# A change to a kernel

A Trainium2 kernel in Tile. Each change is traced through the code before it is run; then its result is given, and at the end why.

## The inputs

From the reference program:

~~~python
D_MODEL = 1024
BATCH = 1
SEQ = 512
DEPTH = 1
DEC_BATCH = 8
DEC_SEQ = 1
PAST_LEN = 256
PAGE_SIZE = 128
HEAD_DIM = 64
DN_HEADS = 8
NSA_HEADS = 8
NSA_KV_HEADS = 2
NSA_GROUP = NSA_HEADS // NSA_KV_HEADS
DN_WIDTH = DN_HEADS * HEAD_DIM
NSA_WIDTH = NSA_HEADS * HEAD_DIM
MIX_WIDTH = DN_WIDTH + NSA_WIDTH
CONV_WIDTH = 4
DN_CONV_DIM = 3 * DN_WIDTH
DN_CHUNK = 64
CMP_BLOCK = 64
SEL_BLOCK = 64
TOP_N = 16
N_LOCAL_BLOCKS = 2
WINDOW = 512
CMP_HIDDEN = 128
Q_BLOCK = 128
NSA_KV_KINDS = 6
MEM_LEN = 256
MEM_HEADS = 4
MEM_HEAD_DIM = D_MODEL // MEM_HEADS
D_FF = 4 * D_MODEL
RMS_EPS = 1e-6
FORCE_SCORE = 1e3
NEG_INF = -1e30
ATTN_SCALE = HEAD_DIM ** -0.5
OFF_DN_QKV = 0
OFF_DN_Z = OFF_DN_QKV + DN_CONV_DIM
OFF_DN_B = OFF_DN_Z + DN_WIDTH
OFF_DN_A = OFF_DN_B + DN_HEADS
OFF_NSA_Q = OFF_DN_A + DN_HEADS
OFF_NSA_KV = OFF_NSA_Q + NSA_WIDTH
OFF_NSA_G = OFF_NSA_KV + NSA_KV_KINDS * NSA_KV_HEADS * HEAD_DIM
IN_COLS = OFF_NSA_G + 3 * NSA_HEADS
~~~

The reference program's inputs, by name, type and shape:

~~~text
x_prompt: float32 [1, 512, 1024]
x_sample: float32 [8, 1, 1024]
mem_prompt: float32 [1, 256, 1024]
cache_nsa_kv: float32 [1, 20, 128, 4, 2, 64]
cache_win_kv: float32 [1, 8, 256, 2, 2, 64]
cache_mem_kv: float32 [1, 8, 256, 2, 4, 256]
state_dn_conv: float32 [1, 8, 3, 1536]
state_dn_rec: float32 [1, 8, 8, 64, 64]
page_table: int32 [8, 2]
ln_mix: float32 [1, 1024]
w_in: float32 [1, 1024, 3368]
dn_conv_w: float32 [1, 4, 1536]
dn_a_log: float32 [1, 8]
dn_dt_bias: float32 [1, 8]
dn_norm: float32 [1, 64]
cmp_pe: float32 [1, 2, 64, 64]
cmp_w1: float32 [1, 2, 4096, 128]
cmp_b1: float32 [1, 2, 128]
cmp_w2: float32 [1, 2, 128, 64]
w_out: float32 [1, 1024, 1024]
ln_mem: float32 [1, 1024]
ln_memkv: float32 [1, 1024]
w_mem_q: float32 [1, 1024, 1024]
w_mem_kv: float32 [1, 1024, 2048]
w_mem_o: float32 [1, 1024, 1024]
ln_ffn: float32 [1, 1024]
w_up: float32 [1, 1024, 4096]
w_down: float32 [1, 4096, 1024]
ln_final: float32 [1024]
~~~

## The kernel

This version passes the check below. Parts that the changes do not touch are left out, as marked.

~~~python
from contextlib import ExitStack
import numpy as np
import concourse.bass as bass
from concourse import mybir
F32 = mybir.dt.float32
F32R = mybir.dt.float32r
BF16 = mybir.dt.bfloat16
I32 = mybir.dt.int32
# ... lines 9 to 14 stand in the diff
NB = 8
HN = (256, 264)
EPS = 1e-6
NEG = -1e30
C_ID, C_TRI, C_SUF, C_BLK, C_CAU, C_I64, C_CMPM, C_CMPA, C_HB, C_XB, C_XC, C_PP = (
    0, 128, 256, 384, 512, 640, 768, 800, 832, 840, 848, 880)
C_COLS = 881
def constants():
    c = np.zeros((128, C_COLS), np.float32)
    p = np.arange(128)[:, None]
    f = np.arange(128)[None, :]
    c[:, C_ID:C_ID + 128] = p == f
    c[:, C_TRI:C_TRI + 128] = p <= f
    c[:, C_SUF:C_SUF + 128] = p > f
    c[:, C_BLK:C_BLK + 128] = p // 64 == f // 64
    c[:, C_CAU:C_CAU + 128] = np.where(f <= p, 0.0, NEG)
    c[:, C_I64:C_I64 + 64] = p % 64 == f[:, :64]
    q = p + 128 * np.arange(4)[None, :]
    ok = (64 * (np.arange(8) + 1) - 1)[None, None, :] <= q[:, :, None]
    c[:, C_CMPM:C_CMPM + 32] = ok.reshape(128, 32)
    c[:, C_CMPA:C_CMPA + 32] = np.where(ok, 0.0, NEG).reshape(128, 32)
    c[:64, C_HB:C_HB + 8] = p[:64] // 8 == np.arange(8)[None, :]
    c[:64, C_XB:C_XB + 8] = np.where(p[:64] // 8 == np.arange(8)[None, :], 0.0, NEG)
    c[:64, C_XC:C_XC + 32] = np.where(p[:64] // 8 == np.arange(32)[None, :] // 4, 0.0, NEG)
    c[:, C_PP] = np.arange(128)
    return c
def dims(c0, n=128):
    return list(range(c0, c0 + n))
def nsa_heads():
    order = []
    for r in range(4):
        order += [r, r + 4]
    return order
def win_columns():
    q0, k0, v0, z0, kv0 = 0, 512, 1024, 1536, 2576
    tiles = []
    for nm, base in (("k", k0), ("q", q0), ("v", v0)):
        tiles += [(f"{nm}{j}", dims(base + 128 * j)) for j in range(4)]
# ... lines 53 to 64 left out
def layout(i):
# ... lines 66 to 68 left out
    def panels(w):
# ... lines 70 to 72 left out
    xp, xs = a["x_prompt"][0], a["x_sample"][:, 0]
    o["xa"] = fm(xp[:256])
    o["xb"] = fm(np.concatenate([xp[256:], xs], 0))
    o["xm"] = fm(a["mem_prompt"][0])
    w = a["w_in"][0]
    o["w_in"] = np.stack([panels(w[:, c])[0, 0] for _, c in win_columns()])
# ... lines 79 to 83 left out
    o["w_out"] = panels(wo[rows])[0]
    o["w_mq"] = panels(a["w_mem_q"][0])[0]
    o["w_mo"] = panels(a["w_mem_o"][0])[0]
    o["w_mk"] = panels(a["w_mem_kv"][0][:, :1024])[0]
    o["w_mv"] = a["w_mem_kv"][0][:, 1024:].reshape(4, 2, 128, 2, 512).transpose(3, 0, 2, 1, 4)
    o["w_up"] = panels(a["w_up"][0])[0]
    o["w_dn"] = panels(a["w_down"][0])
# ... lines 91 to 112 left out
    mem = a["cache_mem_kv"][0]
    o["mkt"] = mem[:, :, 0].reshape(8, 256, 4, 2, 128).transpose(0, 4, 2, 3, 1).reshape(8, 128, 8, 256)
    o["mv"] = mem[:, :, 1].reshape(8, 2, 128, 1024).transpose(0, 2, 1, 3)
# ... lines 116 to 122 left out
def unlayout(r):
# ... lines 124 to 126 left out
    mk = r["mk_o"].reshape(128, 4, 2, 256).transpose(3, 1, 2, 0).reshape(256, 1, 4, 256)
    mv = r["mv_o"].reshape(256, 1, 4, 256)
# ... lines 129 to 131 left out
    out = (
        y[:512].reshape(1, 512, 1024), y[512:].reshape(8, 1, 1024),
        kv[:512, :4].reshape(1, 1, 512, 4, 2, 64), kv[:512, 4:].reshape(1, 1, 512, 2, 2, 64),
        np.concatenate([mk, mv], 1).reshape(1, 1, 256, 2, 4, 256),
        cv[:3].reshape(1, 1, 3, 1536), rp,
        kv[512:, :4].reshape(1, 8, 1, 4, 2, 64), win_s,
        np.concatenate([cs, cv[3:].reshape(8, 1, 1536)], 1).reshape(1, 8, 3, 1536),
        r["rec_s"].transpose(2, 1, 0, 3).reshape(1, 8, 8, 64, 64),
    )
    return tuple(np.ascontiguousarray(x) for x in out)
class Build:
    def __init__(self, tc, I, O, dbg=None):
        self.tc, self.nc, self.I, self.O, self.dbg = tc, tc.nc, I, O, dbg
        self.flip = 0
    def debug(self, name, ap):
        if self.dbg is not None:
            self.dbg(name, ap)
    def mm(self, out, lhsT, rhs, start=True, stop=True):
        self.nc.tensor.matmul(out, lhsT, rhs, start=start, stop=stop, skip_group_check=True)
    def copy(self, out, in_):
        self.flip ^= 1
        if self.flip:
            self.nc.scalar.copy(out, in_)
        else:
            self.nc.vector.tensor_copy(out, in_)
    def transpose(self, out, in_):
        k = in_.shape[0]
        self.nc.tensor.transpose(out, in_, self.ident[:k, :k])
    def psum(self, tag):
        t = self.ps.tile([128, 512], F32, tag=tag, name=f"ps_{tag}", bufs=1 if tag in "ot" else 2)
        return t
    def split(self, hi, lo, x):
        self.nc.scalar.copy(hi, x)
        self.nc.vector.tensor_tensor(lo, x, hi.bitcast(F32), op=ALU.subtract)
    def panel(self, src):
        n = src.shape[-1]
        shape = [128, 8, n] if n <= 128 else [128, 2, n]
        raw = self.wp.tile(shape, F32, tag="raw", name="wraw", bufs=2)
        hi = self.wp.tile(shape, F32R, tag="whi", name="whi", bufs=2)
        lo = self.wp.tile(shape, F32R, tag="wlo", name="wlo", bufs=2)
        self.nc.sync.dma_start(raw[:], src)
        self.split(hi[:], lo[:], raw[:])
        return hi, lo
    def mm3(self, out, ahi, alo, bhi, blo, start, stop):
# ... lines 176 to 198 stand in the diff
        if c == 0:
            nc.scalar.activation(acc[:, :n], x, AF.Square)
            return
        sq = self.tp.tile([128, 264], F32, tag="sq", name="sq", bufs=2)
        nc.scalar.activation(sq[:, :n], x, AF.Square)
        eng.tensor_tensor(acc[:, :n], acc[:, :n], sq[:, :n], op=ALU.add)
    def rstd(self, acc, n, tag="t"):
        nc = self.nc
        ps = self.psum(tag)
        self.mm(ps[:, :n], self.ones[:], acc[:, :n])
        r = self.tp.tile([128, 264], F32, tag="rstd", name="rstd", bufs=2)
        nc.scalar.activation(r[:, :n], ps[:, :n], AF.Ln, bias=self.eps[:, 0:1], scale=1.0 / D)
        nc.scalar.activation(r[:, :n], r[:, :n], AF.Exp, scale=-0.5)
        return r
    def normed(self, x, n, r, gain, hi, lo):
        nc = self.nc
        for c in range(8):
            y = self.tp.tile([128, 264], F32, tag="xn", name="xn", bufs=3)
            xc = x[c // 4][:, c % 4, :] if isinstance(x, list) else x[:, c, :]
            nc.vector.scalar_tensor_tensor(y[:, :n], xc, self.small[:, S_GAIN + 8 * gain + c:S_GAIN + 8 * gain + c + 1],
                                           r[:, :n], op0=ALU.mult, op1=ALU.mult)
            self.split(hi[:, c, :], lo[:, c, :], y[:, :n])
    def xhl(self, h):
        n = HN[h]
        return (self.xnp.tile([128, 8, n], F32R, tag=f"xh{h}", name=f"xh{h}"),
                self.xnp.tile([128, 8, n], F32R, tag=f"xl{h}", name=f"xl{h}"))
    def run(self):
        tc, nc, I = self.tc, self.nc, self.I
        with ExitStack() as es:
            pool = lambda **k: es.enter_context(tc.tile_pool(**k))
            self.cp = pool(name="cp", bufs=1)
            self.xp = pool(name="xp", bufs=1)
            self.xnp = pool(name="xnp", bufs=1)
            self.wp = pool(name="wp", bufs=3)
            self.tp = pool(name="tp", bufs=2)
            self.ps = pool(name="ps", bufs=2, space=bass.MemoryType.PSUM)
            self.dp = pool(name="dp", bufs=1, space=bass.MemoryType.DRAM)
            self.setup()
            self.mixers()
            self.rest()
    def setup(self):
        nc, I, cp = self.nc, self.I, self.cp
# ... lines 241 to 243 left out
        for c in range(0, 8, 2):
            nc.sync.dma_start(self.xh[0][:, c:c + 2, :], I["xa"][:, c:c + 2, :])
        small = self.small = cp.tile([128, S_COLS], F32, name="small")
        nc.sync.dma_start(small[:], I["small"])
        for c in range(0, 8, 4):
            nc.sync.dma_start(self.xh[1][:, c:c + 4, :], I["xb"][:, c:c + 4, :])
        cst = self.cst = cp.tile([128, C_COLS], F32, name="cst")
        nc.sync.dma_start(cst[:], I["consts"])
# ... lines 252 to 261 left out
        self.xn = []
        for h in range(2):
            n = HN[h]
# ... lines 265 to 268 left out
            hl = self.xhl(h)
            self.normed(self.xh[h], n, r, 0, *hl)
            self.xn.append(hl)
    def mixers(self):
        tc, nc, I, O = self.tc, self.nc, self.I, self.O
        with ExitStack() as es:
# ... lines 275 to 279 left out
            names = [n for n, _ in tiles]
            panels = [I["w_in"][j] for j in range(len(tiles))]
# ... lines 282 to 286 left out
            self.vnew = {b: self.mp.tile([8, 128], F32, name=f"vn{b}") for b in ("s", "w")}
            def done(j, h, ps):
                n = names[j]
                if n == "bag":
                    self.bag(h, ps)
                elif n in ("ck", "cv"):
                    self.cmp_tile("ck cv".split().index(n), h, ps)
                elif n[0] in "kqv" and n[1].isdigit():
                    self.dn_tile(n[0], int(n[1]), h, ps)
                elif n[0] == "z":
                    self.z_tile(int(n[1]), h, ps)
                elif n[:2] == "nq":
                    r = int(n[2])
                    t0 = 256 * h
                    nc.scalar.activation(self.nq[:, r, t0:t0 + HN[h]], ps, AF.Copy, scale=0.125)
                else:
                    self.kv_tile(n, h, ps)
            names.append("bag")
            panels.append(I["w_bag"])
            def run(*tiles, group=1):
                self.gemm_pairs([panels[names.index(t)] for t in tiles], self.xn, lambda j, h, ps: done(names.index(tiles[j]), h, ps), group)
            run("bag", "k0", group=2)
            run("k1")
            self.dn_decay()
            run("ck", "cv")
            run("k2", "k3")
            self.cmp_hidden(0)
            self.cmp_blocks(1)
            run("q0", "q1")
            run("q2", "q3")
            self.dn_mats()
            self.dn_solve()
            self.cmp_hidden(1)
            run("v0", "v1")
            run("v2", "v3")
            run("sk", "wk")
            run("sv", "wv")
            self.dn_samples()
# ... lines 325 to 355 stand in the diff
        nc.sync.dma_start(pg[:], I["page_table"])
        self.idx = mp.tile([128, 16], I32, name="idx")
        nc.vector.tensor_scalar(self.idx[:], pg[:], 128.0, self.cst[:, C_PP:C_PP + 1], op0=ALU.mult, op1=ALU.add)
        self.w2 = mp.tile([128, 2, 64], F32, name="w2")
        nc.sync.dma_start(self.w2[:], I["w2"])
    def gather(self, out, k, off):
        self.nc.gpsimd.indirect_dma_start(
            out=out, out_offset=None, in_=self.I["pages"],
            in_offset=bass.IndirectOffsetOnAxis(ap=self.idx[:, k:k + 1], axis=0), element_offset=off)
    def cmp_tile(self, kind, h, ps):
        t0 = 256 * h
        if h == 0:
            self.kvt = getattr(self, "kvt", {})
            self.kvt[kind] = self.ap.tile([128, 520], F32, tag="kv", name="kv")
        self.copy(self.kvt[kind][:, t0:t0 + HN[h]], ps)
        if h:
            self.nc.gpsimd.dma_start(self.O["kvp"][kind], self.kvt[kind][:])
            if kind == 0:
                self.cmp_blocks(0)
    def cmp_blocks(self, kind):
        nc = self.nc
        kv = self.kvt[kind]
        G = self.G = self.xp.tile([128, 81, 32], F32, tag="x", name="G")
        src = kv[:, 0:512].rearrange("p (b k r) -> p b k r", b=8, r=2)
        for g in range(2):
            for par in range(2):
                self.copy(G[64 * par:64 * par + 64, 8 * g:8 * g + 8, :], src[64 * g:64 * g + 64, :, :, par])
        nc.gpsimd.dma_start(G[:, 16, :], self.I["pe"][kind])
        for k in range(16):
            self.gather(G[:, 17 + 4 * k:21 + 4 * k, :].rearrange("p a b -> p (a b)"), k, 128 * kind)
    def cmp_hidden(self, kind):
        nc, mp, ap, G = self.nc, self.mp, self.ap, self.G
        ps1 = self.psum("o")
        for q in range(4):
            w = self.wp.tile([128, 8, 128], F32, tag="raw", name="w1", bufs=2)
            nc.sync.dma_start(w[:], self.I["w1"][kind, q])
            for p in range(8):
                self.mm(ps1[:, 0:81], w[:, p, :], G[:, :, 8 * q + p], start=q + p == 0, stop=q + p == 10)
# ... lines 394 to 423 left out
    def kv_tile(self, n, h, ps):
# ... lines 425 to 434 left out
        self.copy(dst[:, t0:t0 + HN[h]], ps)
# ... lines 436 to 438 left out
        if n[1] == "v":
# ... lines 440 to 442 left out
            self.copy(self.nv[br][:].rearrange("p c f -> p (c f)"), pt[:])
            pt = self.psum("t")
            self.transpose(pt[0:8, 0:128], dst[:, 512:520])
            self.copy(self.vnew[br][:], pt[0:8, 0:128])
# ... lines 447 to 463 left out
    def bag(self, h, ps):
# ... lines 465 to 468 left out
        self.copy(bt[:, 256 * h:256 * h + HN[h]], ps)
# ... lines 470 to 495 left out
        self.be = mp.tile([128, 2, 32], F32, name="be")
# ... lines 497 to 518 left out
    def dn_tile(self, kind, j, h, ps):
        nc, ap, sm = self.nc, self.ap, self.small
        ct = {"q": 0, "k": 4, "v": 8}[kind] + j
        if h == 0:
# ... lines 523 to 525 left out
            nc.scalar.copy(pre[:, 3:259], ps)
            return
        pre = self.pre.pop(ct)
        nc.scalar.copy(pre[:, 259:515], ps[:, 0:256])
        nc.scalar.copy(self.cv[:, ct, 3:11], ps[:, 256:264])
# ... lines 531 to 542 left out
        else:
# ... lines 544 to 549 left out
            for i in range(2):
                dst = self.qk[i][:, :, "qk".index(kind), 128 * j:128 * j + 128]
# ... lines 552 to 560 left out
        if kind == "v":
            self.copy(self.vt[:, :, 128 * j:128 * j + 128], pt)
# ... lines 563 to 578 left out
    def dn_mats(self):
        nc, ap, P = self.nc, self.ap, self.P
        self.aqd = self.dp.tile([4, 128, 8, 128], F32, name="aqd")
        for c in range(4):
            AQ = ap.tile([128, 8, 128], F32, tag=("nb", "Xs")[c % 2], name="AQ", bufs=1)
# ... lines 584 to 599 left out
    def dn_solve(self):
        nc, ap = self.nc, self.ap
        P = self.P[:].rearrange("p c h i -> p (c h) i")
        nb = ap.tile([128, 32, 32], F32, tag="nb", name="nb", bufs=1)
        X = ap.tile([128, 32, 32], F32, tag="Xs", name="Xs", bufs=1)
        blk = [slice(32 * b, 32 * b + 32) for b in range(4)]
        for s in blk:
            nc.vector.transpose(nb[s], P[s, :, s].rearrange("p c i -> p i c"))
# ... lines 608 to 610 left out
        for j in range(31):
# ... lines 612 to 614 left out
            nc.gpsimd.tensor_tensor(tv, nb[:, j + 1:32, j].unsqueeze(2).to_broadcast([128, n, m]),
# ... lines 616 to 620 left out
    def dn_double(self):
# ... lines 622 to 624 left out
        XB = ap.tile([128, 32, 32], F32, tag="nb", name="XB", bufs=1)
        for s in blk[:3]:
            nc.vector.transpose(XB[s].rearrange("p c j -> p j c"), X[s].rearrange("p i j -> p j i"))
        Y = ap.tile([64, 32, 32], F32, tag="Xs", name="Y", bufs=1)
        nc.scalar.copy(Y[0:32], XB[0:32])
        for k0 in (0, 16):
            for lo in (0, 64):
# ... lines 632 to 634 left out
                a, b = slice(lo, lo + 32), slice(lo + 32, lo + 64)
                for k in range(16):
                    self.mm(p[b, k, :], P[a, k0 + k, b], XB[a, k0 + k, :])
                self.copy(ts[b], p[b])
                for k in range(16):
                    self.mm(u[a, k, :], ts[b, k, :], P[b, k0 + k, b])
                    if lo == 0:
                        self.mm(u[b, k, :], P[b, k0 + k, b], ts[b, k, :])
                nc.vector.tensor_scalar(P[a, k0:k0 + 16, b], u[a], -1.0, None, op0=ALU.mult)
                if lo == 0:
                    nc.vector.tensor_scalar(Y[b, k0:k0 + 16, :], u[b], -1.0, None, op0=ALU.mult)
                yield
        for k1 in (0, 8, 16, 24):
# ... lines 648 to 654 left out
            self.copy(ts[64:128], p[64:128])
# ... lines 656 to 658 left out
            yield
# ... lines 660 to 669 left out
    def dn_chain(self):
# ... lines 671 to 676 left out
        def state(c):
            rr = self.vt[:, c, :]
            if c:
# ... lines 680 to 692 left out
                yield
            pv = self.psum("m")
            for h in range(8):
                self.mm(pv[:, 64 * h:64 * h + 64], self.P[:, c, h, :], rr[:, 64 * h:64 * h + 64])
            v = vn[c] = ap.tile([128, 512], F32, tag="acc", name="cvn")
            nc.vector.tensor_tensor(h8(v[:]), h8(pv[:]), bc(self.sg[:, c, 0:8]), op=ALU.mult)
# ... lines 699 to 701 left out
            yield
# ... lines 703 to 714 left out
        def output(c):
            AQ = ap.tile([128, 8, 128], F32, tag="nb", name="cAQ", bufs=1)
# ... lines 717 to 723 left out
            else:
                nc.scalar.copy(o[:], po[:])
# ... lines 726 to 733 left out
        yield from state(0)
        yield
        for c in range(1, 4):
            for i, _ in enumerate(state(c)):
                if c > 1:
                    (norm, keep)[i](c - 2)
                yield
            output(c - 1)
            yield
        norm(2)
        yield
        keep(2)
        output(3)
        yield
        norm(3)
        yield
# ... lines 750 to 753 left out
    def mixed(self):
        for h in range(2):
            hi, lo = self.xs[h]
            for j in range(4):
                self.split(hi[:, 4 + j, 0:256], lo[:, 4 + j, 0:256], self.nq[:, j, 256 * h:256 * h + 256])
            for c in (2 * h, 2 * h + 1):
                t = slice(128 * (c % 2), 128 * (c % 2) + 128)
                self.split(hi[:, 0:4, t], lo[:, 0:4, t], self.kt[:, c, :].rearrange("p (a t) -> p a t", a=4))
            if h:
                self.split(hi[:, 0:4, 256:264], lo[:, 0:4, 256:264], self.osm[:])
                self.split(hi[:, 4:8, 256:264], lo[:, 4:8, 256:264], self.nqs[:])
    def z_tile(self, j, h, ps):
        nc = self.nc
        n = HN[h]
# ... lines 768 to 772 left out
        nc.vector.tensor_tensor(s, ps, s, op=ALU.mult)
        if h:
            nc.vector.tensor_copy(self.zs[:, j, :], s[:, 256:264])
    def dn_gate(self):
        for j in range(4):
            o = self.kt[:, :, 128 * j:128 * j + 128]
            self.nc.gpsimd.tensor_tensor(o, o, self.pre.pop(("z", j))[:, 0:512].rearrange("p (c t) -> p c t", c=4), op=ALU.mult)
    def dn_samples(self):
        nc, ap, mp, sm = self.nc, self.ap, self.mp, self.small
        st = ap.tile([128, 12, 3, 8], F32, tag="DT", name="cs")
        nc.sync.dma_start(st[:], self.I["cs"])
# ... lines 784 to 815 left out
    def dn_state(self):
        nc, ap, mp = self.nc, self.ap, self.mp
        q, k, v, kb, dec = self.sample
        nc.sync.dma_start(self.vt[:], self.I["rec"].rearrange("p c b v -> p c (b v)"))
        po = mp.tile([128, 32], F32, name="so")
        i64 = self.cst[:, C_I64:C_I64 + 64].unsqueeze(1).to_broadcast([128, 8, 64])
        for c in range(4):
            R = self.vt[:, c, :].rearrange("p (b v) -> p b v", b=8)
            b8 = slice(8 * c, 8 * c + 8)
            bc = lambda x: x[:, b8].unsqueeze(2).to_broadcast([128, 8, 64])
            t1 = ap.tile([128, 8, 64], F32, tag="DT", name="st1")
            t2 = ap.tile([128, 8, 64], F32, tag="DT", name="st2")
            nc.gpsimd.tensor_tensor(t1[:], R, bc(kb), op=ALU.mult)
            nc.vector.tensor_tensor(t2[:], i64, bc(v), op=ALU.mult)
            nc.vector.tensor_tensor(t1[:], t1[:], t2[:], op=ALU.add)
            ps = self.psum("m")
            self.mm(ps[:], self.cst[:, C_BLK:C_BLK + 128], t1[:].rearrange("p b v -> p (b v)"))
            nc.gpsimd.tensor_tensor(R, R, bc(dec), op=ALU.mult)
            nc.vector.tensor_tensor(t2[:], ps[:].rearrange("p (b v) -> p b v", b=8), bc(k), op=ALU.mult)
            nc.vector.tensor_tensor(R, R, t2[:], op=ALU.add)
            ps = self.psum("m")
            for b in range(8):
                for e in range(2):
                    r = slice(64 * e, 64 * e + 64)
                    self.mm(ps[r, b:b + 1], R[r, b, :], q[r, 8 * c + b:8 * c + b + 1])
            nc.vector.tensor_copy(po[:, b8], ps[:, 0:8])
        nc.gpsimd.dma_start(self.O["rec_s"].rearrange("p c b v -> p c (b v)"), self.vt[:])
        t = mp.tile([128, 32], F32, name="sot")
        nc.vector.tensor_tensor(t[:], po[:], po[:], op=ALU.mult)
        ps = self.psum("m")
        self.mm(ps[:, 0:32], self.cst[:, C_BLK:C_BLK + 128], t[:])
        nc.scalar.activation(t[:], ps[:, 0:32], AF.Ln, bias=self.eps[:, 0:1], scale=1.0 / 64)
        nc.scalar.activation(t[:], t[:], AF.Exp, scale=-0.5)
        nc.vector.tensor_tensor(po[:], po[:], t[:], op=ALU.mult)
        self.osm = mp.tile([128, 4, 8], F32, name="osm")
        nc.vector.scalar_tensor_tensor(self.osm[:].rearrange("p c b -> p (c b)"), po[:], self.small[:, S_DNN:S_DNN + 1],
                                       self.zs[:].rearrange("p c b -> p (c b)"), op0=ALU.mult, op1=ALU.mult)
    def nsa_cmp_prompt(self):
        nc, ap, mp = self.nc, self.ap, self.mp
        ps = self.psum("m")
        for qi in range(4):
            for r in range(4):
                self.mm(ps[:, 64 * qi + 16 * r:64 * qi + 16 * r + 16], self.nq[:, r, 128 * qi:128 * qi + 128], self.kcz[:])
        s = ap.tile([128, 4, 8, 8], F32, tag="sgm", name="cs")
        m = ap.tile([128, 4, 8], F32, tag="cm", name="cm", bufs=1)
        sv = s[:].rearrange("p q h n -> p (q h) n")
        mv = m[:].rearrange("p q h -> p (q h)")
        bc = lambda o: self.cst[:, o:o + 32].rearrange("p (q n) -> p q n", q=4).unsqueeze(2).to_broadcast([128, 4, 8, 8])
        mb = mv.unsqueeze(2).to_broadcast([128, 32, 8])
        nc.vector.tensor_tensor(s[:], ps[:, 0:256].rearrange("p (q h n) -> p q h n", q=4, h=8), bc(C_CMPA), op=ALU.add)
        nc.vector.tensor_reduce(mv, sv, axis=AX.X, op=ALU.max)
        nc.vector.tensor_tensor(sv, sv, mb, op=ALU.subtract)
        nc.scalar.activation(sv, sv, AF.Exp)
        nc.vector.tensor_tensor(s[:], s[:], bc(C_CMPM), op=ALU.mult)
        nc.vector.tensor_reduce(mv, sv, axis=AX.X, op=ALU.add)
        nc.vector.tensor_scalar(mv, mv, 1e-30, None, op0=ALU.max)
        nc.vector.reciprocal(mv, mv)
        nc.vector.tensor_tensor(m[:], m[:], self.sg[:, :, 16:40:3], op=ALU.mult)
        nc.vector.tensor_tensor(sv, sv, mb, op=ALU.mult)
        pt = self.psum("m")
        for qi in range(4):
            self.transpose(pt[0:64, 128 * qi:128 * qi + 128], s[:, qi].rearrange("p h n -> p (h n)"))
        self.pc = mp.tile([64, 512], F32, name="pc")
        self.copy(self.pc[:], pt[0:64, :])
    def nsa_prompt(self):
        nc, ap, mp = self.nc, self.ap, self.mp
        lo_ = slice(0, 64)
        up_ = slice(64, 128)
        kp = {}
        kpt = self.xp.tile([128, 2, 2, 2, 512], F32R, tag="x", name="kp")
        for x, br in enumerate("sw"):
            for g in range(2):
                t = kp[br, g] = kpt[:, x, g]
                src = self.nk[br][64 * g:64 * g + 64, 0:512]
                for rows in (lo_, up_):
                    nc.scalar.copy(t[rows, 0, :], src)
                for rows in (lo_, up_):
                    nc.vector.tensor_tensor(t[rows, 1, :], src, t[64 * g:64 * g + 64, 0, :].bitcast(F32), op=ALU.subtract)
        po = self.psum("o")
        units = [(r, qi, x, g) for r in range(4) for qi in range(4) for x in range(2) for g in range(2)]
# ... lines 896 to 902 stand in the diff
                src = self.nq[rows, r, 0:512]
                nc.scalar.copy(qpt[rows, g, :], src)
                nc.vector.tensor_tensor(qpt[oth, g, :], src, qpt[rows, g, :].bitcast(F32), op=ALU.subtract)
        def scores(u):
            r, qi, x, g = units[u]
            q = slice(128 * qi, 128 * qi + 128)
            n = 128 * (qi + 1)
            k = kp["sw"[x], g]
            s[u] = self.psum("s")
            self.mm(s[u][:, 0:n], qp[r, g][:, q], k[:, 0, 0:n], True, False)
            self.mm(s[u][:, 0:n], qp[r, g][:, q], k[:, 1, 0:n], False, False)
            self.mm(s[u][:, n - 128:n], self.idb[:], self.caub[:], False, True)
        def weights(u):
            r, qi, x, g = units[u]
            n = 128 * (qi + 1)
            if g == 0:
                m[u // 2] = ap.tile([128, 6], F32, tag="am", name="am", bufs=4)
            mu, su = m[u // 2], s.pop(u)
            p[u] = ap.tile([128, 512], F32, tag="np", name="np")
            nc.vector.tensor_reduce(mu[:, g:g + 1], su[:, 0:n], axis=AX.X, op=ALU.max, negate=True)
            nc.scalar.activation(p[u][:, 0:n], su[:, 0:n], AF.Exp, bias=mu[:, g:g + 1], accum_out=mu[:, 2 + g:3 + g])
        def turn(u):
            n = 128 * (units[u][1] + 1)
            pt, pu = self.psum("t"), p.pop(u)
            for j in range(0, n, 128):
                self.transpose(pt[:, j:j + 128], pu[:, j:j + 128])
            t[u] = ap.tile([128, 512], F32, tag="nt", name="nt")
            (nc.vector.tensor_copy if u % 4 == 3 else nc.scalar.copy)(t[u][:, 0:n], pt[:, 0:n])
        def values(u):
            r, qi, x, g = units[u]
            k = 128 * ((u // 2) % 4) + 64 * g
            rows = slice(64 * g, 64 * g + 64)
            tu = t.pop(u)
            for j in range(qi + 1):
                self.mm(po[:, k:k + 64], tu[:, 128 * j:128 * j + 128], self.nv["sw"[x]][:, j, rows], j == 0, j == qi)
        def add(u):
            r, qi, x, _ = units[u]
            mu = m.pop(u // 2)
            c = 16 + 6 * r + 1 + x
            nc.vector.reciprocal(mu[:, 4:6], mu[:, 2:4])
            nc.vector.tensor_tensor(mu[:, 4:6], mu[:, 4:6], self.sg[:, qi, c:c + 4:3], op=ALU.mult)
            for g in range(2):
                k = 128 * ((u // 2) % 4) + 64 * g
                nc.vector.scalar_tensor_tensor(acc[r][:, qi, g], po[:, k:k + 64], mu[:, 4 + g:5 + g], acc[r][:, qi, g],
                                               op0=ALU.mult, op1=ALU.add)
        def compressed(r):
            acc[r] = ap.tile([128, 4, 2, 64], F32, tag="st", name="nacc", bufs=1)
            pt = self.psum("t")
            for qi in range(4):
                self.mm(pt[:, 128 * qi:128 * qi + 128], self.pc[:, 128 * qi:128 * qi + 128], self.vcz[:, 2 * r:2 * r + 2, :])
            nc.scalar.copy(acc[r][:].rearrange("p q g d -> p (q g d)"), pt[:])
        def finish(r):
            pt = self.psum("t")
            for qi in range(4):
                self.transpose(pt[:, 128 * qi:128 * qi + 128], acc[r][:, qi].rearrange("p g d -> p (g d)"))
            nc.scalar.copy(self.nq[:, r, 0:512], pt[:])
        queries(0)
        compressed(0)
# ... lines 961 to 966 stand in the diff
                values(i - 1)
            if 0 <= i + 1 < n_u:
                weights(i + 1)
            if i - 1 >= 0 and (i - 1) % 2:
                add(i - 1)
                if (i - 1) % 16 == 15:
                    r = (i - 1) // 16
# ... lines 974 to 981 stand in the diff
        kts, vvs = [], []
        for x in range(2):
            kts.append(self.qk[x][:].rearrange("p c x (b t) -> p (c x b) t", t=256))
            vvs.append([self.P[:, 2 * x + i].rearrange("p (a b) t -> p a b t", b=2) for i in range(2)])
        for b in range(8):
            for p in range(2):
                self.gather(kts[0][:, b, 128 * p:128 * p + 128], 2 * b + p, 256)
        for b in range(8):
            for p in range(2):
                self.gather(vvs[0][b // 4][:, b % 4, p, :], 2 * b + p, 384)
        yield
        nc.gpsimd.dma_start(kts[1], self.I["wkt"])
        for i in range(2):
            nc.gpsimd.dma_start(vvs[1][i], self.I["wv"][:, 4 * i:4 * i + 4])
        nc.sync.dma_start(self.O["win_s"], self.I["win"][:, 1:256, :])
        qz = ap.tile([128, 8, 64], F32, tag="sgm", name="qz")
        qa = mp.tile([128, 8, 8], F32, name="qa")
        nc.gpsimd.memset(qz[:].rearrange("p a b -> p (a b)"), 0.0)
        nc.gpsimd.memset(qa[:].rearrange("p a b -> p (a b)"), 0.0)
        for g in range(2):
            rows = slice(64 * g, 64 * g + 64)
            src = self.nq[rows, :, 512:520].rearrange("p r b -> p b r")
            nc.vector.tensor_copy(qa[rows, :, g:8:2], src)
            for b in range(8):
                nc.vector.tensor_copy(qz[rows, b, 8 * b + g:8 * b + 8:2], self.nq[rows, :, 512 + b])
        gate = mp.tile([64, 3], F32, name="gate")
        nc.gpsimd.dma_start(gate[:], self.gsd[:].rearrange("b (h x) -> (b h) x", x=3))
        qaf = qa[:].rearrange("p b h -> p (b h)")
        cm = mp.tile([32, 64], F32, name="ncmp")
        big = mp.tile([128, 2, 64], F32, name="nbig")
        new = mp.tile([8, 64], F32, name="nnew")
        self.nqs = mp.tile([128, 4, 8], F32, name="nqs")
        def softmax(e, x):
            m = ap.tile([64, 2], F32, tag="nm", name="nm", bufs=3)
            nc.vector.tensor_reduce(m[:, 0:1], e, axis=AX.X, op=ALU.max, negate=True)
            nc.scalar.activation(e, e, AF.Exp, bias=m[:, 0:1], accum_out=m[:, 1:2])
            nc.vector.reciprocal(m[:, 1:2], m[:, 1:2])
            nc.vector.tensor_scalar(e, e, m[:, 1:2], gate[:, x:x + 1], op0=ALU.mult, op1=ALU.mult)
# ... lines 1020 to 1038 left out
        yield
        for x, br in enumerate("sw"):
# ... lines 1041 to 1046 left out
            nc.scalar.copy(e[:, 0:256], s[0:64, 0:256])
# ... lines 1048 to 1061 left out
            yield
    def residual(self, xh, acc, c, h, ps):
        self.nc.vector.tensor_tensor(xh[:, c, :], xh[:, c, :], ps, op=ALU.add)
        self.ssq(acc, c, xh[:, c, :], HN[h])
    def rest(self):
        tc, nc, I, O = self.tc, self.nc, self.I, self.O
        X = self.xp.tile([128, 8, 520], F32, tag="x", name="x2")
        self.xh = [X[:, :, 0:256], X[:, :, 256:520]]
        nc.sync.dma_start(self.xh[0], I["xa"])
        nc.sync.dma_start(self.xh[1], I["xb"])
        with ExitStack() as es:
# ... lines 1073 to 1075 left out
            accs = [self.tp.tile([128, 264], F32, tag="ssq", name="ssq") for _ in range(2)]
            self.gemm_pairs([I["w_out"][j] for j in range(8)], self.xs,
                            lambda j, h, ps: self.residual(self.xh[h], accs[h], j, h, ps))
            xs = self.next_norm(accs, 2)
            self.qm = self.mp.tile([128, 8, 520], F32, name="qm")
            self.mem_load()
            def put(j, h, ps):
                nc.scalar.activation(self.qm[:, j, 256 * h:256 * h + HN[h]], ps, AF.Copy, scale=1.0 / 16)
            self.gemm_pairs([I["w_mq"][j] for j in range(8)], xs, put)
            xs = [self.xhl(h) for h in range(2)]
            self.mem_samples(xs)
            accs = [self.tp.tile([128, 264], F32, tag="ssq", name="ssq") for _ in range(2)]
            self.gemm_pairs([I["w_mo"][j] for j in range(8)], xs,
                            lambda j, h, ps: self.residual(self.xh[h], accs[h], j, h, ps))
            xs = self.next_norm(accs, 3)
        with ExitStack() as es:
            pool = lambda **k: es.enter_context(tc.tile_pool(**k))
            self.ap = pool(name="ap3", bufs=2, reuse_waits="tile")
            for q in range(4):
                hs = [(self.ap.tile([128, 8, HN[h]], F32R, tag=f"hh{h}", name=f"hh{h}"),
                       self.ap.tile([128, 8, HN[h]], F32R, tag=f"hl{h}", name=f"hl{h}")) for h in range(2)]
                def up(j, h, ps):
                    n = HN[h]
# ... lines 1099 to 1102 left out
                    self.split(hs[h][0][:, j, :], hs[h][1][:, j, :], s[:, :n])
                self.gemm_pairs([I["w_up"][8 * q + j] for j in range(8)], xs, up)
                if q < 3:
                    dn = lambda j, h, ps: nc.vector.tensor_tensor(self.xh[h][:, j, :], self.xh[h][:, j, :], ps, op=ALU.add)
                else:
                    accs = [self.tp.tile([128, 264], F32, tag="ssq", name="ssq") for _ in range(2)]
                    dn = lambda j, h, ps: self.residual(self.xh[h], accs[h], j, h, ps)
                self.gemm_pairs([I["w_dn"][q, j] for j in range(8)], hs, dn)
            for h in range(2):
                n = HN[h]
                r = self.rstd(accs[h], n)
                for c in range(8):
                    y = self.tp.tile([128, 264], F32, tag="xn", name="y", bufs=3)
                    g = S_GAIN + 32 + c
                    nc.vector.scalar_tensor_tensor(y[:, :n], self.xh[h][:, c, :], self.small[:, g:g + 1], r[:, :n], op0=ALU.mult, op1=ALU.mult)
                    nc.sync.dma_start(O["yb" if h else "ya"][:, c, :], y[:, :n])
    def next_norm(self, accs, gain):
        out = []
        for h in range(2):
            r = self.rstd(accs[h], HN[h])
            hl = self.xhl(h)
            self.normed(self.xh[h], HN[h], r, gain, *hl)
            out.append(hl)
        return out
    def mem_kv(self):
        nc, ap, mp, I = self.nc, self.ap, self.mp, self.I
        xm = [self.wp.tile([128, 4, 256], F32, tag="raw", name="xm", bufs=2) for i in range(2)]
        acc = self.tp.tile([128, 264], F32, tag="ssq", name="ssqm")
        for i in range(2):
            nc.sync.dma_start(xm[i][:], I["xm"][:, 4 * i:4 * i + 4])
        for c in range(8):
            self.ssq(acc, c, xm[c // 4][:, c % 4, :], 256)
        r = self.rstd(acc, 256, "g")
        hi, lo = (self.xnp.tile([128, 8, 256], F32R, tag=t, name="xm") for t in ("xh0", "xl0"))
        self.normed(xm, 256, r, 1, hi, lo)
        yield
        self.mkd = self.dp.tile([128, 8, 256], F32, name="mkd")
        self.mvd = self.dp.tile([256, 1024], F32, name="mvd")
# ... lines 1141 to 1149 stand in the diff
            pv = [self.psum("g"), self.psum("g")]
            for k4 in range(4):
                whi, wlo = self.panel(I["w_mv"][p, k4])
                for m in range(2):
                    ms = slice(128 * m, 128 * m + 128)
# ... lines 1155 to 1165 stand in the diff
        self.mK = []
        for b in range(8):
            t = self.ap.tile([128, 8, 256], F32, tag="mK", name="mK", bufs=4)
            self.nc.sync.dma_start(t[:], self.I["mkt"][b])
            self.mK.append(t)
    def mem_head(self, xs, h):
        nc, ap = self.nc, self.ap
        kr = ap.tile([128, 2, 256], F32, tag="mkr", name="mkr")
        vr = ap.tile([128, 2, 256], F32, tag="mvr", name="mvr")
        nc.sync.dma_start(kr[:], self.mkd[:, 2 * h:2 * h + 2, :])
        nc.sync.dma_start(vr[:], self.mvd[:, 256 * h:256 * h + 256].rearrange("(m p) f -> p m f", p=128))
        k = [ap.tile([128, 2, 256], F32R, tag=f"mk{i}", name=f"mk{i}") for i in range(2)]
        v = [ap.tile([128, 2, 256], F32R, tag=f"mv{i}", name=f"mv{i}") for i in range(2)]
        self.split(k[0][:], k[1][:], kr[:])
        self.split(v[0][:], v[1][:], vr[:])
        for h2 in range(2):
            q = [ap.tile([128, 2, 256], F32R, tag=f"mq{i}", name=f"mq{i}") for i in range(2)]
            self.split(q[0][:], q[1][:], self.qm[:, 2 * h:2 * h + 2, 256 * h2:256 * h2 + 256])
            pT = [ap.tile([128, 2, 256], F32R, tag=f"mp{i}", name=f"mp{i}") for i in range(2)]
            pt = self.psum("t")
            for i in range(2):
                qs = slice(128 * i, 128 * i + 128)
                s = self.psum("s")
                for d in range(2):
                    self.mm3(s[:, 0:256], q[0][:, d, qs], q[1][:, d, qs], k[0][:, d, :], k[1][:, d, :], d == 0, d == 1)
                m = ap.tile([128, 2], F32, tag="mm", name="mmx", bufs=4)
                nc.vector.tensor_reduce(m[:, 0:1], s[:, 0:256], axis=AX.X, op=ALU.max, negate=True)
                p = ap.tile([128, 256], F32, tag="mpp", name="mpp")
                nc.scalar.activation(p[:], s[:, 0:256], AF.Exp, bias=m[:, 0:1], accum_out=m[:, 1:2])
                nc.vector.reciprocal(m[:, 1:2], m[:, 1:2])
                nc.vector.tensor_scalar(p[:], p[:], m[:, 1:2], None, op0=ALU.mult)
                for mt in range(2):
                    self.transpose(pt[:, 256 * mt + 128 * i:256 * mt + 128 * i + 128], p[:, 128 * mt:128 * mt + 128])
            self.split(pT[0][:].rearrange("p a b -> p (a b)"), pT[1][:].rearrange("p a b -> p (a b)"), pt[:])
            for d in range(2):
                fs = slice(128 * d, 128 * d + 128)
                po = self.psum("om"[d])
                for mt in range(2):
                    self.mm3(po[:, 0:256], v[0][:, mt, fs], v[1][:, mt, fs], pT[0][:, mt, :], pT[1][:, mt, :], mt == 0, mt == 1)
                self.split(xs[h2][0][:, 2 * h + d, 0:256], xs[h2][1][:, 2 * h + d, 0:256], po[:, 0:256])
    def mem_samples(self, xs):
# ... lines 1207 to 1214 left out
        self.mem_head(xs, 0)
# ... lines 1216 to 1221 left out
        for b in range(8):
            t = ap.tile([128, 2, 1024], F32, tag="mK", name="mV", bufs=4)
            nc.sync.dma_start(t[:], self.I["mv"][b])
# ... lines 1225 to 1238 left out
        for b4 in range(2):
            self.mem_head(xs, 1 + b4)
# ... lines 1241 to 1245 left out
            for f in range(2):
                self.copy(os_[b4][:, 512 * f:512 * f + 512], po[f][:])
        self.mem_head(xs, 3)
        for h in range(4):
# ... lines 1250 to 1255 left out
            self.split(xs[1][0][:, 2 * h:2 * h + 2, 256:264], xs[1][1][:, 2 * h:2 * h + 2, 256:264], v)
def kernel(**inputs):
    import concourse.bacc as bacc
    import concourse.tile as tile
    from concourse.bass_utils import run_bass_kernel_spmd
    arrays = layout(inputs)
    nc = bacc.Bacc("TRN2", target_bir_lowering=False, num_devices=1)
    I = {n: nc.dram_tensor(f"in_{n}", a.shape, mybir.dt.from_np(a.dtype), kind="ExternalInput").ap() for n, a in arrays.items()}
    O = {n: nc.dram_tensor(f"out_{n}", s, F32, kind="ExternalOutput").ap() for n, s in OUTS.items()}
    with tile.TileContext(nc, **TILE) as tc:
        Build(tc, I, O).run()
    r = run_bass_kernel_spmd(nc, [{f"in_{n}": a for n, a in arrays.items()}], core_ids=[0])
    return unlayout({n: r.results[0][f"out_{n}"] for n in OUTS})
~~~

## The check

Each version is built for the chip and then run in the instruction-level simulator with its race detector on. The run must end, and the outputs must be finite and agree with the reference within bounds. A version can fail by a data race, a semaphore race, a deadlock, NaN or inf, wrong values, a read of memory that it has not written, or a refusal by the build. The simulator fills memory that was never written with NaN and refuses most reads of bytes that still belong to an earlier tile. Tile gives a tile its slot at its first write; tiles of one tag take their slots in the order in which the code first writes them, while other ready work may be reordered; a deadlock over slots is found when the kernel is built.

## Change 1, to the kernel above

~~~diff
--- before.py
+++ after.py
@@ -9,6 +9,7 @@
 AF = mybir.ActivationFunctionType
 ALU = mybir.AluOpType
 AX = mybir.AxisListType
+MANUAL = {mybir.EngineType.PE}
 TILE = dict(schedule_with_timeline_sim=True)
 D = 1024
 T = 512
@@ -176,23 +177,27 @@
         self.mm(out, ahi, bhi, start=start, stop=False)
         self.mm(out, ahi, blo, start=False, stop=False)
         self.mm(out, alo, bhi, start=False, stop=stop)
-    def gemm(self, w, x, n, k0=8):
+    def gemm(self, w, x, n, done):
         hi, lo = w
         ps = self.psum("g")
         m = hi.shape[2]
         for k in range(8):
             self.mm3(ps[:m, :n], hi[:, k, :], lo[:, k, :], x[0][:, k, :], x[1][:, k, :], k == 0, k == 7)
-        return ps[:m, :n]
-    def gemm_pairs(self, panels, xs, done, group=1):
+            if k == 7:
+                done(ps[:m, :n])
+            if k % 2:
+                yield
+    def gemm_group(self, panels, xs, done):
+        ws = [self.panel(p) for p in panels]
+        for h in range(2):
+            for j, w in enumerate(ws):
+                yield from self.gemm(w, xs[h], HN[h], lambda ps: done(j, h, ps))
+    def gemms(self, panels, xs, done, group=1):
         for i in range(0, len(panels), group):
-            for _ in self.gemm_group(panels, range(i, min(i + group, len(panels))), xs, done):
-                pass
-    def gemm_group(self, panels, js, xs, done):
-        ws = [(j, self.panel(panels[j])) for j in js]
-        for h in range(2):
-            for j, w in ws:
-                done(j, h, self.gemm(w, xs[h], HN[h]))
-                yield
+            yield from self.gemm_group(panels[i:i + group], xs, lambda j, h, ps: done(i + j, h, ps))
+    def gemm_pairs(self, *args, **kw):
+        for _ in self.gemms(*args, **kw):
+            pass
     def ssq(self, acc, c, x, n, eng=None):
         nc = self.nc
         eng = eng or nc.gpsimd
@@ -325,31 +330,35 @@
             run("nq0", "nq1")
             run("nq2", "nq3")
             self.nsa_cmp_prompt()
-            z = ((j, t) for t in range(4) for j in self.gemm_group(panels, [names.index(f"z{t}")], self.xn, done))
+            z = self.gemms([panels[names.index(f"z{j}")] for j in range(4)], self.xn, self.z_tile)
+            with tc.manual_schedule(engines=MANUAL):
+                self.woven(z)
+            self.xs = [self.xhl(h) for h in range(2)]
+            self.mixed()
+    def woven(self, z):
             for _ in self.dn_double():
-                next(z, None)
+                for _ in range(4):
+                    next(z, None)
             for _ in z:
                 pass
             chain, nsa, mem, samples = self.dn_chain(), self.nsa_prompt(), self.mem_kv(), self.nsa_samples()
-            for i, _ in enumerate(chain):
-                for _ in range(3):
-                    next(nsa)
+            n = 0
+            for i, _ in enumerate(nsa):
                 next(mem, None)
-                if i == 7:
-                    next(samples)
-            self.dn_gate()
-            self.dn_state()
-            next(samples)
-            for i, _ in enumerate(nsa):
                 if i % 2:
-                    next(mem, None)
-                if i == 12:
+                    n += 1
+                    if n == 8:
+                        next(samples)
+                    if next(chain, 0) == 0 and n < 100:
+                        n = 100
+                        self.dn_gate()
+                        self.dn_state()
+                        next(samples)
+                if i % 2 and n == 104:
                     next(samples)
             for _ in mem:
                 pass
             next(samples)
-            self.xs = [self.xhl(h) for h in range(2)]
-            self.mixed()
     def load_pages(self):
         nc, I, mp = self.nc, self.I, self.mp
         pg = mp.tile([128, 16], I32, name="pg")
@@ -896,7 +905,7 @@
         n_u = len(units)
         qp, acc, m, s, p, t = {}, {}, {}, {}, {}, {}
         def queries(r):
-            qpt = ap.tile([128, 2, 512], F32R, tag=("Xs", "nb")[r % 2], name="qp", bufs=1)
+            qpt = ap.tile([128, 2, 512], F32R, tag="Xs", name="qp", bufs=1)
             for g in range(2):
                 qp[r, g] = qpt[:, g]
                 rows, oth = (lo_, up_) if g == 0 else (up_, lo_)
@@ -961,6 +970,8 @@
         for i in range(-2, n_u + 2):
             if 0 <= i + 2 < n_u:
                 scores(i + 2)
+                if i + 3 in (16, 32, 48):
+                    queries((i + 3) // 16)
             if 0 <= i < n_u:
                 turn(i)
             if 0 <= i - 1 < n_u:
@@ -974,8 +985,6 @@
                     finish(r)
                     if r < 3:
                         compressed(r + 1)
-            if i % 16 == 8 and i < 48:
-                queries(i // 16 + 1)
             yield
     def nsa_samples(self):
         nc, ap, mp = self.nc, self.ap, self.mp
@@ -1141,9 +1150,7 @@
         mk = self.xnp.tile([128, 8, 256], F32, tag="xh1", name="mk")
         mv = self.xnp.tile([128, 2, 1024], F32, tag="xl1", name="mv")
         for j in range(8):
-            ps = self.gemm(self.panel(I["w_mk"][j]), (hi, lo), 256)
-            self.copy(mk[:, j, :], ps)
-            yield
+            yield from self.gemm(self.panel(I["w_mk"][j]), (hi, lo), 256, lambda ps: self.copy(mk[:, j, :], ps))
         for o in (self.mkd[:], self.O["mk_o"]):
             nc.gpsimd.dma_start(o, mk[:])
         for p in range(2):
@@ -1155,11 +1162,9 @@
                     for k in range(2):
                         kk = 2 * k4 + k
                         self.mm3(pv[m][:], hi[:, kk, ms], lo[:, kk, ms], whi[:, k, :], wlo[:, k, :], kk == 0, kk == 7)
-                if k4 < 3:
-                    yield
-            for m in range(2):
-                self.copy(mv[:, m, 512 * p:512 * p + 512], pv[m][:])
-            yield
+                        if kk == 7:
+                            self.copy(mv[:, m, 512 * p:512 * p + 512], pv[m][:])
+                        yield
         for o in (self.mvd[:], self.O["mv_o"]):
             nc.gpsimd.dma_start(o.rearrange("(m p) f -> p m f", p=128), mv[:])
     def mem_load(self):
~~~

### Trace

1. The diff in order.
- `MANUAL` names the PE engine.
- `gemm` becomes a generator that calls `done` at `k == 7` and yields after odd `k`. `gemm_group`, `gemms` and `gemm_pairs` are rebuilt with relative indices. PSUM tag "g" and tags raw/whi/wlo are involved.
- `mixers` moves the weave into `woven` under `tc.manual_schedule`, with new counters for chain, mem and samples.
- `qp` uses only SBUF tag "Xs", and `queries` is called from a new place.
- `mem_kv` yields inside matmul groups on "g".

2. Indices and late binding. `gemms` passes `lambda j, h, ps: done(i + j, h, ps)`, and `gemm_group` passes `lambda ps: done(j, h, ps)`. Are `i`, `j`, `h` still current at the call? `done` runs inside the current `gemm`, before `yield from` returns. For run("bag","k0", group=2): i=0, j=0,1, h=0 then 1, giving `tiles[0]`, `tiles[1]`. For eight panels with group 1, i=7, j=0 gives 7. For z, `self.z_tile` receives 0..3, as `int(n[1])` did. In `mem_kv`, `mk[:, j, :]` is copied before j advances. Names resolve.

3. Inside `gemm`, at k=7 the third `mm3` matmul has stop, then `done(ps[:m, :n])`, then the yield. Reads follow the whole accumulation in program order. Yields fall at k=1,3,5,7: four per gemm.

4. dn_double with z. Yields are 2×2 from `k0`/`lo` and 4 from `k1`, so 8. Each takes four `next(z)`, exactly one gemm. z holds 4 panels × 2 halves × 4 = 32 yields, and 8×4 = 32. A "g" accumulation is therefore never left open when dn_double resumes, whatever PSUM tags its unprinted lines take. `for _ in z` then finishes the generator.

5. qp on one slot. Tag "Xs" has `bufs=1`. Y from dn_double is earlier and that generator is exhausted first. `queries(0)` is before the loop. At i=13, `scores(15)` is issued and then `i + 3 == 16` calls `queries(1)`; unit 15 is the last with r=0. At i=14, `scores(16)` reads `qp[1, g]`. Likewise i=29 and i=45 for r=2 and 3. The old qp has no later reader, so the new one waits only for issued matmuls. Does `finish` overwrite `nq[:, r]` before `queries(r)` reads it? `finish(0)` is at i=16, touching r=0; `queries(3)` is at i=45, before `finish(3)`. Sound.

6. Why "nb" matters with PE fixed. `output(c)` takes cAQ on "nb", `bufs=1`. Had qp for r=1 still occupied it, an earlier chain matmul would wait on later score matmuls. With qp off "nb", each cAQ follows XB or another cAQ whose matmuls are earlier in PE order. No cycle there.

7. Other slots held across a yield in PE order.
- "s": at a yield only `s[i+2]` lives, since `weights(i+1)` pops the older; two slots.
- "t": `turn` copies out within its step; `finish` and `compressed` are also complete within a step.
- "o": `po` lives over all of nsa, as its only printed user here.
- "m": `pv` and dn_state's `ps` are consumed in their own step.
- "g": mem holds one bank per w_mk gemm, then both `pv` banks.

PSUM totals 1+1+2+2+2 = 8 banks, unchanged.

8. mem trips. First yield after `normed`; 8×4 = 32 from `w_mk`; 2×4×2×2 = 32 from the value part: 65. nsa yields for range(-2, 66): 68, so mem ends within it. For p=0, m=0, k4=3, k=1 gives kk=7 and the copy of `pv[0]`; m=1 follows. p=1 then takes new "g" tiles whose predecessors have all their uses issued. whi/wlo have two slots and one live panel. The groups use separate banks, and the Trainium skill says that the first matmul's flag clears bits only in its own 2 KiB bank, so interleaving does not disturb sums.

9. Could samples need "g" while `pv` holds both? Its third step falls at n=104. Its score PSUM tags stand in lines 1020 to 1061, left out; no verdict can rest on them.

10. Chain counts. `state(0)` yields once, then a bare yield: 2. c=1: state 3,4, `output(0)` 5. c=2: 6,7, `output(1)` 8. c=3: 9,10, `output(2)` 11. Then 12, 13, 14, plus whatever 750 to 753 hold. `next(chain, 0)` gives None while alive and 0 at the end. With 14 yields, trip 15 sets n=100 and runs `dn_gate`, `dn_state`, samples step 2. Trips 16 to 19 reach 104: step 3. There are 34 odd trips, so that is reached; the final `next(samples)` is step 4, and samples has four yields. `n < 100` prevents a second `dn_gate`. All match.

11. The first samples step is earlier than before. Formerly it came after chain yield 8; now `if n == 8: next(samples)` stands before the eighth `next(chain, 0)`, so seven yields are done and `output(1)` is not. The gather writes `kts[0]`, which is all of `qk[0]` (chunks 0 and 1), and `P[:, 0]`, `P[:, 1]`. Does anything later read them? `self.P[:, c, h, :]` is read in `state(c)`; those reads of states 0, 1 and 2 are issued, and state 3 reads `P[:, 3]`. For `qk[0]`, the remaining chunk-1 step to check is `output(1)`. Its printed lines allocate cAQ, and `else: nc.scalar.copy(o[:], po[:])` for one branch suggests that the other branch adds a separately made term. Lines 717 to 723 are left out. `state(2)`, which comes after chunk 1's state, has already run up to its last yield, so a query-times-state product for chunk 1 would most naturally have been formed in `state(1)`. No printed line shows a late read of `qk[0]`.

12. Second step writes. It fills `qk[1]` and `P[:, 2:4]` after chain exhaustion, and `dn_state` loads `vt` after the last `state`. `self.xs` and `mixed` come after mem, whose mk and mv on xh1/xl1 are then stored. No conflict.

13. Operands. No new operand shapes arise; the copies from PSUM are on ScalarE or VectorE, and slices stay within 512 columns.

14. Weighing. No printed line gives a certain fault. The riskiest new access is the gather into `qk[0]` one chain step before `output(1)`. On the printed lines the chunk-0 and chunk-1 readers of `P` close it for P, while for `qk[0]` only the unseen lines could reopen it, as wrong values. Second is a PE-order cycle over slots, closed for "Xs" and "nb" by `tag="Xs"` with `queries` after the last `scores` of each r. The forecast is a pass.

Verdict before the run: it passes the check (chance of passing: 68 in 100).

### Result

The version passed the check.

## Why change 1 passed

A near version deadlocked:

~~~text
DeadlockException: Deadlock detected!
Tile x2_5438 (needed by I-5439, InstDMACopy from kernel.py::1079) is waiting for a slot of tag 'x' of pool 'xp' (bufs=1); all of that tag's slots are held by kp_3104.
Tile cAQ_3797 (needed by I-3798, InstDMACopy from kernel.py::726) is waiting for a slot of tag 'nb' of pool 'ap' (bufs=1); all of that tag's slots are held by qp_3506.
Tile whi_4006 (needed by I-4009, InstTensorCopy from kernel.py::165) is waiting for a slot of tag 'whi' (without tag= or offset=, a tile's tag is its name) of pool 'wp' (bufs=2); all of that tag's slots are held by whi_3607, whi_3859.
[cut]
~~~

From that version to this one:

~~~diff
--- before.py
+++ after.py
@@ -906,5 +906,5 @@
         qp, acc, m, s, p, t = {}, {}, {}, {}, {}, {}
         def queries(r):
-            qpt = ap.tile([128, 2, 512], F32R, tag=("Xs", "nb")[r % 2], name="qp", bufs=1)
+            qpt = ap.tile([128, 2, 512], F32R, tag="Xs", name="qp", bufs=1)
             for g in range(2):
                 qp[r, g] = qpt[:, g]
@@ -971,4 +971,6 @@
             if 0 <= i + 2 < n_u:
                 scores(i + 2)
+                if i + 3 in (16, 32, 48):
+                    queries((i + 3) // 16)
             if 0 <= i < n_u:
                 turn(i)
@@ -984,6 +986,4 @@
                     if r < 3:
                         compressed(r + 1)
-            if i % 16 == 8 and i < 48:
-                queries(i // 16 + 1)
             yield
     def nsa_samples(self):
~~~

PE order is fixed inside `tc.manual_schedule(engines=MANUAL)`, so a PE instruction cannot overtake one waiting for a slot. The easiest break was the one-slot "nb" tag, which cAQ in `output(c)` also uses.

The near version took `qp` for odd r from "nb", in `queries` at `i % 16 == 8`. `queries(1)` ran at i=8. Its last reader is `scores(31)`, issued at i=29. `output(1)` precedes the eighth chain yield, reached on the eighth odd trip after nsa body i=13, so its matmuls stand in PE order before `scores(16)` at i=14. They need cAQ, cAQ needs the qp slot, and that slot is freed only by later scores: a cycle. The message names this pair: `cAQ_3797` waits on "nb", held by `qp_3506`. That the chunk is `output(1)` comes from the code. The x2 and whi waits are likely downstream.

The rule, from the code and the message: under a fixed engine order, a slot's holder must have all its readers on that engine before the next user's reader there. Here `tag="Xs"` leaves "nb" to cAQ, and `queries((i + 3) // 16)` follows the last scores of the old r, at i=13, 29 and 45. The pre-change kernel had the same "nb" lines; the PE order was not fixed there, so later scores could likely go ahead.

The trace in hindsight. The forecast was right. Steps 5 and 6 decided it: at i=13 `scores(15)` is issued before `queries(1)`, and step 6 states the cycle that the near version hit. The recounts hold: 8×4 = 32 z yields, 65 mem yields, 68 nsa yields, 34 odd trips, 14 printed chain yields, four samples yields.

Step 11 rested on a guess about left-out lines ("most naturally"); step 9 left samples' PSUM tags open. Step 14 ranked the slot cycle second to the gather, although the cycle is the risk a run shows. The pass settles for the simulator that the early gather into `qk[0]` gives no wrong values, which is not shown for the chip; that the unseen tags cause no deadlock over slots is settled when the kernel is built.

To carry over. When a change fixes one engine's instruction order, check for every one-slot tag shared by woven generators that all the holder's readers on that engine come before the next tile's readers.
